# A change to a kernel

A Trainium2 kernel in Tile. Each change is traced through the code before it is run; then its result is given, and at the end why.

## The inputs

From the reference program:

~~~python
D_MODEL = 1024
BATCH = 1
SEQ = 512
DEPTH = 1
HEAD_DIM = 64
D_MIX = D_MODEL
GDN_HEADS = (D_MIX // 2) // HEAD_DIM
GDN_WIDTH = GDN_HEADS * HEAD_DIM
SWA_Q_HEADS = (D_MIX - GDN_WIDTH) // HEAD_DIM
SWA_KV_HEADS = 2
SWA_GROUP = SWA_Q_HEADS // SWA_KV_HEADS
SWA_WIDTH = SWA_Q_HEADS * HEAD_DIM
SWA_KV_WIDTH = SWA_KV_HEADS * HEAD_DIM
WINDOW = 128
CONV_WIDTH = 4
CHUNK = 64
D_FF = ((8 * D_MODEL // 3 + 255) // 256) * 256
PROJ_WIDTH = 4 * GDN_WIDTH + 2 * GDN_HEADS + SWA_WIDTH + 2 * SWA_KV_WIDTH
EPS = 1e-6
N_META = 16
N_BRANCH = 4
POOL_WINDOWS = (2, 4, 8, 16)
POOL_GROUP = 64
POOL_W = POOL_GROUP * 4
MLA_HEADS = 8
QK_NOPE = 64
QK_ROPE = 32
V_DIM = 64
Q_RANK = 256
KV_RANK = 128
ROPE_THETA = 10000.0
MLA_W = MLA_HEADS * V_DIM
Q_BLOCK = 128
CONF_W = 256
CONF_K = 31
SC_W = 256
SC_K = 3
IN_W = sum(IN_SPLITS)
_drawn_inputs = setup_inputs
def setup_inputs(seed=0):
    out = dict(first_inputs(seed))
    for name, value in second_inputs(seed + 1).items():
        if name != "x":
            out[name + "_2"] = value
    return out
def setup_inputs(seed=0):
    import zlib
    import numpy as np
    out = dict(_drawn_inputs(seed))
    spreads = {}
    factors = {'q_norm_w': 3.929,
     'k_norm_w': 4.373,
     'gate_bias_2': 8.0,
     'pool_scale_2': 19.297,
     'q_norm_g_2': 8.0,
     'kv_norm_g_2': 8.0,
     'conf_dw_b_2': 6.435,
     'conf_ln_g_2': 23.499,
     'conf_ln_b_2': 50.204,
     'sinks': 4.001}
    for name, (base, spread) in spreads.items():
        noise = np.random.default_rng([zlib.crc32(name.encode()), seed]).standard_normal(out[name].shape)
        drawn = base * np.exp(spread * noise) if base else spread * noise
        out[name] = __import__('jax').numpy.asarray(drawn.astype(out[name].dtype))
    for name, factor in factors.items():
        out[name] = (out[name] * factor).astype(out[name].dtype)
    return out
~~~

## The kernel

This version passes the check below. Parts that the changes do not touch are left out, as marked.

~~~python
from contextlib import ExitStack
import numpy as np
import concourse.bass as bass
import concourse.tile as tile
from concourse import mybir
F32 = mybir.dt.float32
F32R = mybir.dt.float32r
I32 = mybir.dt.int32
AF = mybir.ActivationFunctionType
ALU = mybir.AluOpType
AX = mybir.AxisListType
PSUM = bass.MemoryType.PSUM
P = 128
T = 512
D = 1024
KD = 8
NB = 4
NOSYNC = mybir.DependencyInfo(mybir.DependencyClass.NoSync, mybir.DependencyReason.DATA)
# ... lines 19 to 26 stand in the diff
OUT_AT = ("qkT", "Kt", "Z", "kT", "Vt", "Z")
FFN_W_AT = (0, 1, 5, 7)
STAT_AT = (2, 4)
HEADS_AT = (1, 2, 3, 5, 8, 11, 13, 15)
# ... lines 31 to 34 left out
Z2 = ("ckv", "cq", "ga", "a", "pv", "sc", "sx", "bg", "pg", "cg", "sg", "mg", "gl")
# ... lines 36 to 47 left out
for _n, _w in (("ident", 128), ("negq", 128), ("tri", 128), ("negm", 128), ("lev", 128), ("dist", 256),
# ... lines 49 to 73 left out
def _rope():
    inv = (1.0 / (10000.0 ** (np.arange(0, 32, 2, dtype=np.float32) / np.float32(32)))).astype(np.float32)
# ... lines 76 to 86 left out
def _pack(inp):
    f = {k: np.asarray(v) for k, v in inp.items()}
    def tiles(w, cols=None):
# ... lines 90 to 104 left out
    order = []
# ... lines 106 to 122 left out
    cs = lambda o, n: [r(o + P * i, o + P * i + P) for i in range(n)]
# ... lines 124 to 151 left out
    def put(n, m):
        v[:, VEC[n]:VEC[n] + m.shape[1]] = m
    put("c", cols(f["c"][0]))
    put("b_ada", cols(f["b_ada"][0]))
    put("norm1", cols(f["norm1_w"][0]))
    put("norm2", cols(f["norm2_w"][0]))
    put("pre", cols(f["pre_norm_g_2"][0]))
    cw = f["conv_w"][0][:, 0, :].reshape(4, 12, P)
    put("conv", cw.transpose(2, 1, 0).reshape(P, 48))
    two = lambda u: np.concatenate([u, u])[:, None]
    put("gdnw", two(f["gdn_norm_w"][0]))
    put("qw", two(f["q_norm_w"][0]))
    put("kw", two(f["k_norm_w"][0]))
    put("gbias", cols(f["gate_bias_2"][0]))
    put("pscale", cols(f["pool_scale_2"][0]))
    put("qg", cols(f["q_norm_g_2"][0]))
    put("kvg", cols(f["kv_norm_g_2"][0]))
    put("cdw", f["conf_dw_w_2"][0].reshape(31, 2, P).transpose(2, 1, 0).reshape(P, 62))
    put("cdb", cols(f["conf_dw_b_2"][0]))
    put("lng", cols(f["conf_ln_g_2"][0]))
    put("lnb", cols(f["conf_ln_b_2"][0]))
    put("scw", f["sc_dw_w_2"][0].reshape(3, 2, P).transpose(2, 1, 0).reshape(P, 6))
# ... lines 174 to 177 left out
class Halves:
    def __init__(self, a, b):
        self.t = (a, b)
    def __getitem__(self, idx):
        k = idx[1]
# ... lines 183 to 189 stand in the diff
    const = pool("const")
    res = pool("res")
    wp = pool("wp")
    hm = pool("hm")
    st = pool("st")
    ps = pool("ps", space=PSUM)
    banks = {"mm": (0, 1, 2, 3), "g": (4, 5), "sm": (6, 7), "inv": (0, 1, 2), "rec": (4,), "so": (5,),
             "swa": (3, 7), "po": (6,), "out": (0, 1, 2)}
    turns = {}
    def psum(stream="mm"):
        i = turns[stream] = turns.get(stream, -1) + 1
        t = banks[stream][i % len(banks[stream])]
        return ps.tile([P, 512], F32, tag=f"b{t}", name=f"ps_{stream}")
# ... lines 203 to 205 left out
    def xtile(k):
        return res.tile([P, T], F32, name=f"x{k}", tag=f"x{k}")
    xT = [xtile(k) for k in range(KD)]
    S.dma_start(out=vec, in_=A["vec"])
    for k in range(KD):
        nc.sync.dma_start(out=xT[k], in_=A["xT"][k])
# ... lines 212 to 216 left out
    G.memset(ones, 1.0)
    def vc(name, i=0):
        return vec[:, VEC[name] + i:VEC[name] + i + 1]
    def cc(name, w, o=0):
        if CST[name] < NCB:
            return cst[:, CST[name] + o:CST[name] + o + w]
        return csta[:, CST[name] - NCB + o:CST[name] - NCB + o + w]
    ident = cc("ident", P)
    def load_w(ap, split=True, n=8, eng=V, into=None):
        raw = wp.tile([P, 8, P], F32, tag="raw", name="raw", bufs=3)
# ... lines 227 to 230 left out
        S.activation(out=hi[:, 0:n, :], in_=raw[:, 0:n, :], func=AF.Copy)
        eng.tensor_tensor(out=lo[:, 0:n, :], in0=raw[:, 0:n, :], in1=hi[:, 0:n, :].bitcast(F32), op=ALU.subtract)
        return hi, lo
    def split(src, hi, lo, scale=None, eng=V):
        S.activation(out=hi, in_=src, func=AF.Copy, scale=1.0 if scale is None else scale)
# ... lines 236 to 240 left out
        S.activation(out=t, in_=t, func=AF.Copy, scale=s)
    def mm3(dst, w, wk, x, first=True, last=True):
# ... lines 243 to 249 left out
    S.activation(out=ct, in_=c0, func=AF.Tanh, scale=0.5)
    V.scalar_tensor_tensor(out=cact, in0=ct, scalar=1.0, in1=c0, op0=ALU.add, op1=ALU.mult)
    V.tensor_scalar(out=cact, in0=cact, scalar1=0.5, scalar2=None, op0=ALU.mult)
    mod = const.tile([P, 48], F32, name="mod")
    def gemv(how, acc, views, after=None):
        n = acc.shape[1]
        for k, src in enumerate(views):
            c = cact[:, k:k + 1]
            if how == "V":
                if k == 0:
                    ins = V.tensor_scalar(out=acc, in0=src, scalar1=c, scalar2=None, op0=ALU.mult)
                    if after is not None:
                        tc.add_manual_dep(ins.ins, after.ins.name, NOSYNC, reason="order")
# ... lines 263 to 266 left out
            else:
                S.activation(out=src, in_=src, func=AF.Copy, scale=c)
                G.tensor_tensor(out=acc, in0=acc, in1=src, op=ALU.add)
    early = []
    def early_slots():
        for tag, n in (("qkT", 8), ("Z", 8), ("Kt", 1), ("Vt", 1), ("kT", 4), ("qT", 4)):
            if n == 1:
                t = gp.tile([P, 4, T], F32, tag=tag, name="ada")
                early.extend(t[:, i, :] for i in range(4))
            else:
                early.extend(gp.tile([P, T], F32, tag=tag, name="ada", bufs=n) for _ in range(n))
    def ada1_load(k):
        raws = []
        for i in range(4):
            t = early.pop(0)
            nc.sync.dma_start(out=t, in_=A["ada1"][k, i])
            raws.append(t)
        return raws
    def adaln1(k, how, raws, after=None):
        views = [raws[kk // 2][:, kk % 2 * 2 * P:kk % 2 * 2 * P + 2 * P] for kk in range(KD)]
        pt = psum("sm")
        if how == "E":
# ... lines 289 to 292 left out
        else:
            acc = accp.tile([P, T], F32, tag="acc", name="acc", bufs=2)[:, 0:2 * P]
            gemv(how, acc, views, after)
# ... lines 296 to 302 stand in the diff
            raws = ring()
            w = 2 * T // len(raws)
            for n, raw in enumerate(raws):
                nc.sync.dma_start(out=raw, in_=src[:, n * w:(n + 1) * w])
# ... lines 307 to 312 stand in the diff
        c = 16 + 4 * g
        for j in range(4):
# ... lines 315 to 320 stand in the diff
        p_ = t.shape[0]
        yt = st.tile([P, 32], F32, tag="rsy" + sfx, name="rsy", bufs=2)
        zt = st.tile([P, 32], F32, tag="rsz" + sfx, name="rsz", bufs=2)
        y, z = yt[0:p_, 0:w], zt[0:p_, 0:w]
        V.tensor_scalar(out=y.bitcast(I32), in0=t.bitcast(I32), scalar1=1, scalar2=None, op0=ALU.logical_shift_right)
        V.tensor_scalar(out=y.bitcast(I32), in0=y.bitcast(I32), scalar1=-1.0, scalar2=float(0x5F3759DF),
                        op0=ALU.mult, op1=ALU.add)
# ... lines 328 to 331 left out
    def work(w=T):
        return st.tile([P, TM], F32, tag="work", name="work", bufs=4)[:, 0:w]
    def rms_stat(tiles, n, width=T, scratch=work):
        acc = st.tile([P, T], F32, tag="sqacc", name="sqacc")
        S.activation(out=acc[:, 0:width], in_=tiles[0], func=AF.Square)
# ... lines 337 to 341 left out
        pt = psum("sm")
        for b in range(nb):
            w = min(P, width - b * P)
            ins = E.matmul(pt[0:w, b:b + 1], acc[:, b * P:b * P + w], ones[:, 0:1], start=True, stop=True)
        w = min(P, width)
        rs = st.tile([P, NB], F32, tag="rs", name="rs", bufs=2)
        V.tensor_scalar(out=rs[0:w, 0:nb], in0=pt[0:w, 0:nb], scalar1=1.0 / n, scalar2=EPS, op0=ALU.mult, op1=ALU.add)
        rsqrt(rs[0:w, 0:nb], nb)
        return rs, ins
    def rms_spread(rs, width=T):
        bc = psum("g")
        for b in range(-(-width // P)):
            w = min(P, width - b * P)
            ins = E.matmul(bc[:, b * P:b * P + w], rs[0:w, b:b + 1].to_broadcast([w, P]), ident[0:w, 0:w],
                           start=True, stop=True)
        return bc, ins
    def rms_bc(tiles, n, width=T):
# ... lines 359 to 361 left out
        V.scalar_tensor_tensor(out=a, in0=mod[:, sc:sc + 1], scalar=1.0, in1=w, op0=ALU.add, op1=ALU.mult)
        t1 = work()
        V.tensor_tensor(out=t1, in0=xt, in1=bc, op=ALU.mult)
        S.activation(out=t1, in_=t1, func=AF.Identity, scale=a, bias=mod[:, sh:sh + 1])
        split(t1, hh, hl)
    gp = pool("gp")
    gs = pool("gs")
    sw = pool("sw")
    early_slots()
    raws, fw = [], []
    def first_w(i):
        if i == 0:
            raw = wp.tile([P, 8, P], F32, tag="raw", name="raw", bufs=3)[:, :, 0:64]
            nc.sync.dma_start(out=raw, in_=A["gab"])
            w = sw.tile([P, 8, 64], F32R, tag="sc", name="wgab", bufs=2)
# ... lines 377 to 381 left out
        raw = load_w(A["win"][FIRST[i] - 1], split=False)
# ... lines 383 to 413 left out
        for w, pt in zip(fw[1:], fp[1:]):
            mm3(pt, w, [k], [h[k]], first=k == 0, last=k == KD - 1)
    started = dict(zip(FIRST, fp))
    def spare_w(i):
        raw = load_w(A["win"][i - 1], split=False)
        parts = []
        for n in range(2):
            a_, b_ = [gp.tile([P, T], F32R, tag="qkT", name="wfirst", bufs=8) for _ in range(2)]
# ... lines 422 to 429 left out
        pt = psum()
        mm3(pt, w, range(KD), h)
        return pt
    def g2k(tag, bufs=1, dt=F32):
        return gp.tile([P, T], dt, tag=tag, name=tag, bufs=bufs)
# ... lines 435 to 437 left out
    pt = proj(0)
    gab = xtile(0)
    S.activation(out=gab[0:64, :], in_=pt[0:64, :], func=AF.Copy)
    pt = psum("sm")
# ... lines 442 to 446 left out
    S.activation(out=gsum, in_=ptv[:, :, 0:16], func=AF.Copy)
    V.tensor_tensor(out=gsum, in0=ptv[:, :, 32:48], in1=gsum, op=ALU.add)
    b8 = lambda ap: ap.rearrange("p (b h) -> p b h", b=NB)
    r8 = lambda ap: ap.rearrange("p (o h) -> p o h", o=1).to_broadcast([P, NB, 8])
    xa, mn, ea, z, z2, po, ga, beta = [sp[:, i, :] for i in range(8)]
    V.tensor_tensor(out=b8(xa), in0=gsum[:, :, 0:8], in1=r8(rows[:, 0:8]), op=ALU.add)
    S.activation(out=b8(beta), in_=gsum[:, :, 8:16], func=AF.Tanh, scale=0.5)
    V.tensor_scalar(out=beta, in0=beta, scalar1=0.5, scalar2=0.5, op0=ALU.mult, op1=ALU.add)
    V.tensor_scalar(out=mn, in0=xa, scalar1=-1.0, scalar2=None, op0=ALU.mult)
    V.tensor_tensor(out=mn, in0=mn, in1=xa, op=ALU.min)
    S.activation(out=ea, in_=mn, func=AF.Exp)
    V.tensor_scalar(out=z, in0=ea, scalar1=2.0, scalar2=None, op0=ALU.add)
    V.reciprocal(out=z, in_=z)
    V.tensor_tensor(out=z, in0=z, in1=ea, op=ALU.mult)
    V.tensor_tensor(out=z2, in0=z, in1=z, op=ALU.mult)
    V.tensor_scalar(out=po, in0=z2, scalar1=1.0 / 17, scalar2=None, op0=ALU.mult)
    for d in (15, 13, 11, 9, 7, 5, 3):
        V.scalar_tensor_tensor(out=po, in0=po, scalar=1.0 / d, in1=z2, op0=ALU.add, op1=ALU.mult)
    V.scalar_tensor_tensor(out=po, in0=po, scalar=1.0, in1=z, op0=ALU.add, op1=ALU.mult)
    V.tensor_scalar(out=xa, in0=xa, scalar1=0.0, scalar2=None, op0=ALU.max)
    V.scalar_tensor_tensor(out=po, in0=po, scalar=2.0, in1=xa, op0=ALU.mult, op1=ALU.add)
    al = gs.tile([P, 8], F32, name="al")
    S.activation(out=al, in_=rows[:, 8:16], func=AF.Exp)
    V.scalar_tensor_tensor(out=b8(ga), in0=b8(po), scalar=-1.0, in1=r8(al), op0=ALU.mult, op1=ALU.mult)
    pt = psum("sm")
    E.matmul(pt[:, 0:32], cc("tri", P), ga, start=True, stop=True)
    gcol = gs.tile([P, 32], F32, name="gcol")
    V.tensor_copy(out=gcol, in_=pt[:, 0:32])
    egc = gs.tile([P, 32], F32, name="egc")
    S.activation(out=egc, in_=gcol, func=AF.Exp)
    pt = psum("sm")
    E.matmul(pt[:, 0:32], ones, ga, start=True, stop=True)
    kdx = gs.tile([P, 32], F32, name="kdx")
    V.tensor_tensor(out=kdx, in0=pt[:, 0:32], in1=gcol, op=ALU.subtract)
    S.activation(out=kdx, in_=kdx, func=AF.Exp)
    dec = gs.tile([P, 4, 4], F32, name="dec")
    for e in range(2):
        S.activation(out=dec[64 * e:64 * e + 64, :, :].rearrange("p q b -> p b q"),
                     in_=pt[64 * e:64 * e + 64, 0:32].rearrange("p (b q e) -> p b q e", b=NB, e=2)[:, :, :, e], func=AF.Exp)
    pt = psum("sm")
    E.transpose(pt[0:32, 0:P], gcol, ident)
    grow = gs.tile([32, P], F32, name="grow")
    S.activation(out=grow, in_=pt[0:32, 0:P], func=AF.Copy)
    gdram = tc.dram_tile([32, P], F32, name="gdram")
    S.dma_start(out=gdram, in_=grow)
    Zf, Zi, qkT = {}, {}, {}
    for b in range(NB):
        for e in range(2):
            Zf[b, e] = gp.tile([P, T], F32, tag="Z", name="Z", bufs=8)
            nc.sync.dma_start(out=Zf[b, e].rearrange("p (q t) -> p q t", q=4),
                              in_=gdram.rearrange("(o b q e) t -> o b q e t", o=1, b=NB, e=2)[:, b, :, e, :].to_broadcast([P, 4, P]))
    hconv = const.tile([P, 48], F32, name="hconv")
    V.tensor_scalar(out=hconv, in0=vec[:, VEC["conv"]:VEC["conv"] + 48], scalar1=0.5, scalar2=None, op0=ALU.mult)
    turn = [0]
# ... lines 501 to 513 stand in the diff
        S.activation(out=th, in_=y, func=AF.Tanh)
        ins = V.scalar_tensor_tensor(out=dst, in0=th, scalar=1.0, in1=y, op0=ALU.add, op1=ALU.mult)
        for f in fill[0:FILL]:
            with tc.issue_after(ins.ins):
                f()
        del fill[0:FILL]
    def kstat(pt, dst, scale):
        sq = work()
        S.activation(out=sq, in_=pt, func=AF.Square)
        V.tensor_reduce(out=dst, in_=sq.rearrange("p (g d) -> p g d", d=64), axis=AX.X, op=ALU.add)
        V.tensor_scalar(out=dst, in0=dst, scalar1=scale, scalar2=EPS, op0=ALU.mult, op1=ALU.add)
        rsqrt(dst, 8)
    qT, kT = {}, {}
    rk = gs.tile([P, 3, NB * 8], F32, name="rk")
    Kt = gp.tile([P, 4, T], F32, tag="Kt", name="Kt")
    Vt = gp.tile([P, 4, T], F32, tag="Vt", name="Vt")
    gz = gp.tile([P, 4, T], F32, tag="gz", name="gz")
    rq = gs.tile([P, 3, NB * 8], F32, name="rq")
    x16 = gs.tile([P, T], F32, name="x16")
    tile_of = lambda kind, p: 1 + 6 * (p // 2) + 2 * kind + p % 2
    def head_sums(src, dst, p):
        pt = psum("g")
        tr4(src, pt)
        sq = work()
        S.activation(out=sq, in_=pt, func=AF.Square)
        V.tensor_reduce(out=dst.rearrange("p (b q e) -> p b q e", b=NB, e=2)[:, :, p, :],
# ... lines 540 to 542 left out
        kT[p] = g2k("kT", 4)
# ... lines 544 to 546 left out
        V.tensor_scalar(out=rk[:, 0, :], in0=rk[:, 0, :], scalar1=EPS, scalar2=None, op0=ALU.add)
        V.reciprocal(out=rk[:, 1, :], in_=rk[:, 0, :])
        V.tensor_tensor(out=rk[:, 1, :], in0=rk[:, 1, :], in1=beta, op=ALU.mult)
        V.tensor_copy(out=rk[:, 2, :], in_=rk[:, 0, :])
        rsqrt(rk[:, 2, :], 32)
        V.tensor_tensor(out=rk[:, 2, :], in0=rk[:, 2, :], in1=rk[:, 0, :], op=ALU.mult)
    def key_rows(p):
        pt = psum("g")
        for b in range(NB - 1):
            E.transpose(pt[:, b * P:(b + 1) * P], kT[p][:, b * P:(b + 1) * P], ident)
        w = (NB - 1) * P
        V.tensor_tensor(out=Kt[:, p, 0:w].rearrange("p (b e d) -> p b e d", e=2, d=64),
                        in0=pt[:, 0:w].rearrange("p (b e d) -> p b e d", e=2, d=64),
                        in1=kdx.rearrange("p (b q e o) -> p b q e o", b=NB, e=2, o=1)[:, 0:NB - 1, p, :, :]
                        .to_broadcast([P, NB - 1, 2, 64]), op=ALU.mult)
    def queries(p):
        qT[p] = g2k("qT", 4)
        conv_silu(tile_of(1, p), p, qT[p])
        head_sums(qT[p], rq[:, 0, :], p)
    def values(p):
        vT = xtile(6 + p % 2)
        conv_silu(tile_of(2, p), 8 + p, vT)
        pt = psum("g")
        tr4(vT, pt)
        V.tensor_tensor(out=Vt[:, p, :].rearrange("p (b e d) -> p b e d", e=2, d=64),
                        in0=pt.rearrange("p (b e d) -> p b e d", e=2, d=64),
                        in1=rk[:, 2, :].rearrange("p (b q e o) -> p b q e o", b=NB, e=2, o=1)[:, :, p, :, :]
                        .to_broadcast([P, NB, 2, 64]), op=ALU.mult)
    def a3(t):
        return t.rearrange("p (b t) -> p b t", b=NB)
    def bcm(ap):
# ... lines 578 to 589 stand in the diff
        def part(q):
            hd = b * 8 + 2 * q + e
            V.scalar_tensor_tensor(out=dt[:, q * P:(q + 1) * P], in0=gr[:, q * P:(q + 1) * P],
                                   scalar=gcol[:, hd:hd + 1], in1=cc("negm", P), op0=ALU.subtract, op1=ALU.add)
# ... lines 594 to 597 left out
    per_head = lambda t, n=16: t.rearrange("p (h o) -> p h o", o=1).to_broadcast([P, t.shape[1], n])
    per_row = lambda t, n=32: t.rearrange("p (o r) -> p o r", o=1).to_broadcast([P, n, t.shape[1]])
    def key_products(b, e):
        at = Zf[b, e]
        o, sl_ = 64 * e, slice(b * P, (b + 1) * P)
        kk = []
        def part(q):
            if q == 0:
                kk.append(psum("blk"))
                for i in range(4):
                    E.matmul(kk[0][:, i * P:(i + 1) * P], kT[i][o:o + 64, sl_], kT[i][o:o + 64, sl_], start=True, stop=True)
            c, hd = slice(q * P, (q + 1) * P), b * 8 + 2 * q + e
            V.scalar_tensor_tensor(out=at[:, c], in0=kk[0][:, c], scalar=rk[:, 1, hd:hd + 1], in1=qkT[b, e][:, c],
                                   op0=ALU.mult, op1=ALU.mult)
            if q == 3:
                for g in range(4):
                    w = slice(32 * g, 32 * g + 32)
                    S.activation(out=c32[0][w, b * 8 + e:b * 8 + 8:2, :], in_=a3(at)[w, :, w], func=AF.Copy)
        fill.extend(lambda q=q: part(q) for q in range(4))
    c32 = []
    def block_inverse():
        lo = gs.tile([P, T], F32R, tag="on", name="a16l")
        hi = gs.tile([P, T], F32R, tag="tt", name="a16h")
        av = c32[0][:, :, 0:16]
        V.tensor_scalar(out=av, in0=av, scalar1=cc("m2", 1), scalar2=None, op0=ALU.mult)
        V.scalar_tensor_tensor(out=av, in0=c32[0][:, :, 16:32], scalar=cc("m2", 1, 1), in1=av, op0=ALU.mult, op1=ALU.add)
        split(av, g16(hi), g16(lo))
        sel = [sw.tile([P, T], F32R, tag=t, name="sel", bufs=2 if t == "pT" else 1) for t in ("ksT", "Vs", "pT", "pT")]
        for j in range(4):
            G.tensor_tensor(out=a3(sel[j]), in0=bcm(cc("blk", P)),
                            in1=cc("m16", 16)[:, j:16:4].rearrange("p (j o) -> p j o", o=1).to_broadcast([P, 4, P]), op=ALU.mult)
        x = g16(x16)
        V.tensor_copy(out=x, in_=per_row(cc("m16", 16)))
        for j in range(15):
            n = 15 - j
            ne = n + n % 2
            pt = psum("blk")[:, 0:32 * ne]
            for i, w in enumerate((lo, hi)):
                E.matmul(pt, sel[j % 4][:, j // 4 * P:j // 4 * P + P], g16(w)[:, :, 16 - ne:16], start=i == 0, stop=i == 1)
            tmp = gs.tile([P, T], F32, tag="vn", name="tmp", bufs=2)[:, 0:32 * n].rearrange("p (h r) -> p h r", r=n)
# ... lines 638 to 702 stand in the diff
    h3 = lambda t: t.rearrange("p (h d) -> p h d", h=8)
    blk = lambda t, b, hd: t[b, hd % 2][:, hd // 2 * P:hd // 2 * P + P]
    def recur(b):
        s = slice(b * P, (b + 1) * P)
        St = states[-1]
        tt = gs.tile([P, 4, P], F32, tag="tt", name="tt")
        if b:
# ... lines 710 to 715 stand in the diff
        lo, hi = slice(0, 64), slice(64, P)
        half = lambda t, hd, r, c: t[b, hd % 2][r, hd // 2 * P + c.start:hd // 2 * P + c.stop]
        hs = lambda hd: slice(hd * 64, hd * 64 + 64)
        for hd in range(8):
# ... lines 720 to 733 stand in the diff
                o = 64 * (hd % 2)
                q = hd // 2
                E.matmul(pS[o:o + 64, q * 64:(q + 1) * 64], Kt[:, q, b * P + o:b * P + o + 64], vn[:, hd * 64:(hd + 1) * 64],
                         start=True, stop=True)
            Sn = gs.tile([P, 4, 64], F32, tag="St", name="St", bufs=3)
            psv = pS[:, 0:256].rearrange("p (q d) -> p q d", q=4)
            if b:
                V.tensor_tensor(out=Sn, in0=St, in1=dec[:, :, b:b + 1].to_broadcast([P, 4, 64]), op=ALU.mult)
                V.tensor_tensor(out=Sn, in0=Sn, in1=psv, op=ALU.add)
# ... lines 743 to 748 stand in the diff
        on = gs.tile([P, T], F32, tag="on", name="on")
        if b:
            state_product(on, qT, St, b, "so")
        po_ = psum("so")
        for hd in range(8):
            E.matmul(po_[:, hd * 64:(hd + 1) * 64], blk(qkT, b, hd), vn[:, hd * 64:(hd + 1) * 64], start=True, stop=True)
        if b:
            V.tensor_tensor(out=on, in0=on, in1=po_, op=ALU.add)
        else:
            S.activation(out=on, in_=po_, func=AF.Copy)
        sq = work()
        S.activation(out=sq, in_=on, func=AF.Square)
        f0 = gs.tile([P, 8], F32, tag="fs", name="fs", bufs=2)
        V.tensor_reduce(out=f0, in_=h3(sq), axis=AX.X, op=ALU.add)
        V.tensor_tensor(out=f0, in0=f0, in1=rq[:, 1, b * 8:b * 8 + 8], op=ALU.mult)
        V.tensor_scalar(out=f0, in0=f0, scalar1=EPS, scalar2=None, op0=ALU.add)
# ... lines 765 to 774 stand in the diff
        S.activation(out=th, in_=pt, func=AF.Tanh, scale=0.5)
        V.scalar_tensor_tensor(out=gz[:, p, :], in0=th, scalar=1.0, in1=pt, op0=ALU.add, op1=ALU.mult)
        G.tensor_scalar(out=gz[:, p, :], in0=gz[:, p, :], scalar1=hgw, scalar2=None, op0=ALU.mult)
    hgw = const.tile([P, 1], F32, name="hgw")
    V.tensor_scalar(out=hgw, in0=vc("gdnw"), scalar1=0.5, scalar2=None, op0=ALU.mult)
    qkw = const.tile([P, 1], F32, name="qkw")
    V.tensor_tensor(out=qkw, in0=vc("qw"), in1=vc("kw"), op=ALU.mult)
    ring2 = lambda: [sw.tile([P, 4, 256], F32, tag="sc", name="ada", bufs=2).rearrange("p a b -> p (a b)")]
    banks.update({"mm": (0, 1, 2), "blk": (3, 7), "sm": (6,)})
    keys(0)
    queries(0)
    adaln2(0, "A", ring2)
    for p in range(1, 4):
# ... lines 788 to 792 left out
        if p == ADA_AT[0]:
            adaln2(1, "A", ring2)
    key_scales()
    c32.append(sw.tile([P, 32, 32], F32, tag="sc", name="c32", bufs=2))
# ... lines 797 to 800 left out
    for n, f in enumerate(rest):
# ... lines 802 to 807 left out
        if n in ADA_AT[1]:
            adaln2(2 + ADA_AT[1].index(n), "A", ring2)
    for p in range(4):
        key_rows(p)
    V.tensor_scalar(out=rq[:, 0, :], in0=rq[:, 0, :], scalar1=EPS, scalar2=None, op0=ALU.add)
    rsqrt(rq[:, 0, :], 32)
    V.scalar_tensor_tensor(out=rq[:, 1, :], in0=rq[:, 0, :], scalar=1.0 / 4096, in1=rq[:, 0, :], op0=ALU.mult, op1=ALU.mult)
    V.tensor_scalar(out=rq[:, 2, :], in0=rq[:, 0, :], scalar1=0.125, scalar2=None, op0=ALU.mult)
    pt = proj(17)
    kraw = xtile(6)
    S.activation(out=kraw, in_=pt, func=AF.Copy)
    pt = psum("g")
    tr4(kraw, pt)
    rks = gs.tile([P, 8], F32, name="rks")
    kstat(pt, rks, 1.0 / 64)
    V.tensor_tensor(out=kraw.rearrange("p (g d) -> p g d", d=64), in0=pt.rearrange("p (g d) -> p g d", d=64),
                    in1=rks.rearrange("p (g o) -> p g o", o=1).to_broadcast([P, 8, 64]), op=ALU.mult)
    pt = psum("g")
    tr4(kraw, pt)
    ksT = sw.tile([P, T], F32, name="ksT")
    V.tensor_scalar(out=ksT, in0=pt, scalar1=qkw, scalar2=None, op0=ALU.mult)
    pt = proj(18)
    vraw = xtile(7)
    S.activation(out=vraw, in_=pt, func=AF.Copy)
    pt = psum("g")
    tr4(vraw, pt)
    Vs = sw.tile([P, T], F32, name="Vs")
# ... lines 835 to 841 stand in the diff
        qsT.append(t)
        pt = psum("g")
        tr4(t, pt)
# ... lines 845 to 852 stand in the diff
        sc = sw.tile([P, 4, 256], F32, tag="sc", name="sc", bufs=2)
        for jj in range(2):
            pp = psum("swa")
            for j in (2 * jj, 2 * jj + 1):
                f = (j % 2) * 256
                k0 = (b - 1) * P if b else 0
                E.matmul(pp[:, f + c0_:f + 256], qsT[j][o:o + 64, b * P:(b + 1) * P], ksT[o:o + 64, k0:(b + 1) * P],
                         start=True, stop=True)
            for j in (2 * jj, 2 * jj + 1):
                f = (j % 2) * 256
                V.scalar_tensor_tensor(out=sc[:, j, c0_:256], in0=pp[:, f + c0_:f + 256],
                                       scalar=rqs[:, j, b, kv:kv + 1], in1=cc("dist", 256 - c0_, c0_),
                                       op0=ALU.mult, op1=ALU.add)
        sm = gs.tile([P, 4, 4], F32, tag="smx", name="smx", bufs=2)
        mx, es, dn, nm = [sm[:, i, :] for i in range(4)]
        V.tensor_reduce(out=mx, in_=sc[:, :, c0_:256], axis=AX.X, op=ALU.max)
        V.tensor_tensor(out=mx, in0=mx, in1=cc("slope", 4, 4 * kv), op=ALU.mult)
        V.tensor_tensor(out=mx, in0=mx, in1=rows[:, 16 + 4 * kv:20 + 4 * kv], op=ALU.max)
        V.tensor_scalar(out=nm, in0=mx, scalar1=-1.0, scalar2=None, op0=ALU.mult)
        V.tensor_tensor(out=es, in0=rows[:, 16 + 4 * kv:20 + 4 * kv], in1=mx, op=ALU.subtract)
        S.activation(out=es, in_=es, func=AF.Exp)
        for j in range(4):
            S.activation(out=sc[:, j, c0_:256], in_=sc[:, j, c0_:256], func=AF.Exp, scale=2.0 ** -(4 * kv + j + 1),
                         bias=nm[:, j:j + 1], accum_out=dn[:, j:j + 1])
        V.tensor_tensor(out=dn, in0=dn, in1=es, op=ALU.add)
        V.reciprocal(out=dn, in_=dn)
        for j in range(4):
# ... lines 880 to 925 stand in the diff
    def mixed_split(c):
        for k in (4, 5, 6, 7, 0, 1, 2, 3):
            split((qsT[k - 4] if k >= 4 else gz[:, k, :])[:, c], mixed[k][0][:, c], mixed[k][1][:, c])
    def old_slots(tag):
        if tag in ("Kt", "Vt", "gz"):
            t = gp.tile([P, 4, T], F32R, tag=tag, name="kept")
            return [t[:, i, :] for i in range(4)]
        if tag == "sc":
            ts = [sw.tile([P, 4, 256], F32R, tag=tag, name="kept", bufs=2).rearrange("p a b -> p (a b)") for _ in range(2)]
            return [t[:, i * T:(i + 1) * T] for t in ts for i in range(2)]
        return [gp.tile([P, T], F32R, tag=tag, name="kept", bufs=4 if tag in ("kT", "qT") else 8) for _ in range(4)]
    def kept_w(ap, tag):
        raw = load_w(ap, split=False)
        t = old_slots(tag)
        for n in range(2):
            split(raw[:, 4 * n:4 * n + 4, :].rearrange("p a b -> p (a b)"), t[2 * n], t[2 * n + 1])
        return Halves(t[0], t[2]), Halves(t[1], t[3])
    wout = {}
    def out_proj(c, also=()):
        for n, m in enumerate((4, 5, 6, 7, 0, 1, 2, 3)):
            if m not in wout:
                wout[m] = load_w(A["wout"][m]) if n < 2 else kept_w(A["wout"][m], OUT_AT[n - 2])
# ... lines 948 to 961 left out
    V.scalar_tensor_tensor(out=a2, in0=mod[:, 32:40], scalar=1.0, in1=vec[:, VEC["norm2"]:VEC["norm2"] + KD],
                           op0=ALU.add, op1=ALU.mult)
# ... lines 964 to 972 left out
        return rms_stat([x[:, c] for x in xT], D, 256, lambda: sw.tile([P, T], F32, tag="pT", name="sq", bufs=2))
# ... lines 974 to 988 left out
    rs, ins = half_stat(HALF[1])
    with tc.issue_after(ins.ins):
        first_half(2, HALF[0])
    bc, ins = rms_spread(rs, 256)
# ... lines 993 to 1002 left out
    for j in range(NF):
# ... lines 1004 to 1013 left out
        S.activation(out=th, in_=pg, func=AF.Tanh, scale=0.5)
        fa = ff.tile([P, T], F32, tag="fa", name="fa", bufs=2)
        V.scalar_tensor_tensor(out=fa, in0=th, scalar=1.0, in1=pg, op0=ALU.add, op1=ALU.mult)
        V.tensor_tensor(out=fa, in0=fa, in1=pu, op=ALU.mult)
        ah = ff.tile([P, T], F32R, tag=f"ah{j}", name=f"ah{j}")
        al_ = ff.tile([P, T], F32R, tag=f"al{j}", name=f"al{j}")
        split(fa, ah, al_, scale=0.5)
# ... lines 1021 to 1024 left out
        if j in (8, 12):
            adaln2(6 + (j == 12), "V", lambda: [ff.tile([P, T], F32, tag=late.pop(), name="ada") for _ in range(2)])
    for m in range(KD):
        pt = psum()
# ... lines 1029 to 1032 left out
        V.scalar_tensor_tensor(out=xT[m], in0=pt, scalar=mod[:, 40 + m:41 + m], in1=xT[m], op0=ALU.mult, op1=ALU.add)
# ... lines 1034 to 1084 left out
    def znorm(name, i, dst, full=False):
        for pt, c in zproj(name, i, full):
            d = dst[:, c] if full else dst
            ins = V.tensor_tensor(out=d, in0=pt, in1=rstd[:, c], op=ALU.mult)
# ... lines 1089 to 1092 left out
    def zsilu(name, i, dst=None):
# ... lines 1094 to 1097 left out
        dst = z if dst is None else dst
# ... lines 1099 to 1133 left out
    raw = load_w(A["win2"][0], split=False)
# ... lines 1135 to 1146 left out
    NK = 2
# ... lines 1148 to 1154 left out
    raw = load_w(A["wukv"], split=False).rearrange("p a b -> p (a b)")
# ... lines 1156 to 1243 left out
    def short_conv(i):
# ... lines 1245 to 1250 left out
        wj = lambda j: vc("scw", 3 * i + j)
# ... lines 1252 to 1293 left out
    def mla_head(hd):
        if hd % 4 == 0:
            raw = load_w(A["wuq"][hd // 4], split=False)
# ... lines 1297 to 1308 left out
        kb = hd % NK
# ... lines 1310 to 1344 left out
        po_ = psum("o")
        for b in range(NB + 1):
            nk = NM if b == 0 else P
            i0 = max(b - 1, 0)
# ... lines 1349 to 1432 left out
    for k in range(KD):
        raw = wp.tile([P, 8, P], F32, tag="raw", name="raw", bufs=3)
# ... lines 1435 to 1443 left out
    for b in range(NB):
# ... lines 1445 to 1447 left out
        for n in range(2):
# ... lines 1449 to 1454 left out
            pp = sa.tile([P, T], F32, tag=("ph", "pl")[n], name="pp", bufs=2)
            pts.append(pp)
            for c in (slice(0, T),) if n == 0 or b < NB - 1 else (slice(0, 256), slice(256, T)):
                po_ = psum()[:, 0:c.stop - c.start]
# ... lines 1459 to 1496 left out
~~~

## The check

Each version is built for the chip and then run in the instruction-level simulator with its race detector on. The run must end, and the outputs must be finite and agree with the reference within bounds. A version can fail by a data race, a semaphore race, a deadlock, NaN or inf, wrong values, a read of memory that it has not written, or a refusal by the build. The simulator fills memory that was never written with NaN and refuses most reads of bytes that still belong to an earlier tile. Tile gives a tile its slot at its first write; tiles of one tag take their slots in the order in which the code first writes them, while other ready work may be reordered; a deadlock over slots is found when the kernel is built.

## Change 1, to the kernel above

~~~diff
--- before.py
+++ after.py
@@ -19,8 +19,13 @@
 FIRST = (0, 1, 2, 7)
 SPARE = (3, 8)
 ADA_ON = "VAEVAVEV"
-ADA_AT = (2, (3, 4), (3, 6))
-TURNS = (0, 0, 1, 1, 0, 2, 1, 2, 3, 2, 3, 3)
+ADA_AT = (2, (3, 4))
+DENSE = ("Q0", "i0", "Q1", "i0", "Q2", "i0", "Q3", "i0", "z0", "i0", "z1", "d0", "z2", "z3")
+CHAIN = ("r0", "i1", "s", "a4", "r0", "i1", "s", "r0", "i1", "s", "r0", "i1", "s", "s", "r1", "i1",
+         "s", "r1", "d1", "s", "s", "r1", "o0", "i2", "s", "r1", "i2", "s", "s", "r1", "i2", "s",
+         "r2", "i2", "s", "a4", "i2", "s", "a5", "o0", "r2", "d2", "s", "r2", "o1", "s", "i3", "r2",
+         "i3", "s", "r2", "i3", "s", "r3", "i3", "s", "a5", "i3", "s", "o1", "r3", "d3", "s", "r3",
+         "o2", "s", "r3", "s", "o2", "s", "o3", "o3")
 FILL = 8
 TAPS = 2
 INV_AT = 3
@@ -183,7 +188,19 @@
         return self.t[k // 4][:, k % 4 * P:k % 4 * P + P]
 def build(ctx, tc, A, out):
     nc = tc.nc
-    V, S, G, E = nc.vector, nc.scalar, nc.gpsimd, nc.tensor
+    V, S, G = nc.vector, nc.scalar, nc.gpsimd
+    class Ordered:
+        strict, last = False, None
+        def put(self, ins):
+            if self.strict and self.last is not None:
+                tc.add_manual_dep(ins.ins, self.last.ins.name, NOSYNC, reason="order")
+            self.last = ins
+            return ins
+        def matmul(self, *a, **k):
+            return self.put(nc.tensor.matmul(*a, **k))
+        def transpose(self, *a, **k):
+            return self.put(nc.tensor.transpose(*a, **k))
+    E = Ordered()
     scope = [ctx]
     def pool(name, bufs=1, **kw):
         return scope[0].enter_context(tc.tile_pool(name=name, bufs=bufs, **kw))
@@ -296,7 +313,7 @@
             for j in range(2):
                 E.matmul(pt[:, j:j + 1], acc[:, j * P:(j + 1) * P], ones[:, 0:1], start=True, stop=True)
         V.tensor_tensor(out=mod[:, k:k + 9:8], in0=pt[:, 0:2], in1=vec[:, VEC["b_ada"] + k:VEC["b_ada"] + k + 9:8], op=ALU.add)
-    def adaln2(g, how, ring):
+    def adaln2_steps(g, how, ring):
         views = []
         for i in range(4):
             src = A["ada2"][g, i].rearrange("p a b -> p (a b)")
@@ -307,6 +324,7 @@
                 views += [raw[:, j:j + T] for j in range(0, w, T)]
         acc = accp.tile([P, T], F32, tag="acc", name="acc", bufs=2)
         gemv(how, acc, views)
+        yield
         pt = psum("sm")
         for j in range(4):
             E.transpose(pt[:, j * P:(j + 1) * P], acc[:, j * P:(j + 1) * P], ident)
@@ -315,6 +333,10 @@
             S.activation(out=acc[:, j * P:(j + 1) * P], in_=pt[:, j * P:(j + 1) * P], func=AF.Copy,
                          accum_out=mod[:, c + j:c + j + 1])
         V.tensor_tensor(out=mod[:, c:c + 4], in0=mod[:, c:c + 4], in1=vec[:, VEC["b_ada"] + c:VEC["b_ada"] + c + 4], op=ALU.add)
+        yield
+    def adaln2(g, how, ring):
+        for _ in adaln2_steps(g, how, ring):
+            pass
     accp = pool("accp", 2)
     last_rs = [None]
     def rsqrt(t, w, sfx=""):
@@ -501,13 +523,11 @@
     fill = []
     def conv_silu(i, ct_, dst):
         pt = proj(i)
-        raw = xtile(turn[0] % 2)
-        S.activation(out=raw, in_=pt, func=AF.Copy)
         y = xtile(2 + turn[0] % 2)
         wj = lambda j: hconv[:, ct_ * 4 + j:ct_ * 4 + j + 1]
         S.activation(out=y, in_=pt, func=AF.Copy, scale=wj(3))
         for j in (1, 2, 3):
-            V.scalar_tensor_tensor(out=y[:, j:T], in0=raw[:, 0:T - j], scalar=wj(3 - j), in1=y[:, j:T],
+            V.scalar_tensor_tensor(out=y[:, j:T], in0=pt[:, 0:T - j], scalar=wj(3 - j), in1=y[:, j:T],
                                    op0=ALU.mult, op1=ALU.add)
         th = xtile(4 + turn[0] % 2)
         turn[0] += 1
@@ -578,12 +598,6 @@
         return ap.rearrange("p (o t) -> p o t", o=1).to_broadcast([P, NB, P])
     def htile(tag):
         return hm.tile([P, TM], F32, tag=tag, name=tag)[:, 0:T]
-    rot = {"n": 0}
-    def tmp_tile(b):
-        if b == 0:
-            return work()
-        rot["n"] += 1
-        return htile(f"l{4 + rot['n'] % 4}")
     def decay(b, e):
         dt = qkT[b, e] = g2k("qkT", 8)
         gr = Zf[b, e]
@@ -638,65 +652,74 @@
             V.tensor_tensor(out=tmp, in0=pt.rearrange("p (h r) -> p h r", r=ne)[:, :, ne - n:ne],
                             in1=x[:, :, j:j + 1].to_broadcast([P, 32, n]), op=ALU.mult)
             V.tensor_tensor(out=x[:, :, j + 1:16], in0=x[:, :, j + 1:16], in1=tmp, op=ALU.subtract)
+    stream_of = lambda b: "sm" if b == 0 else "inv"
+    def decayed(b):
+        s = slice(b * P, (b + 1) * P)
+        qk = [psum(stream_of(b)) for _ in range(2)]
+        for q in range(4):
+            for e in range(2):
+                o = 64 * e
+                E.matmul(qk[e][:, q * P:(q + 1) * P], kT[q][o:o + 64, s], qT[q][o:o + 64, s], start=True, stop=True)
+        for e in range(2):
+            V.tensor_tensor(out=qkT[b, e], in0=qk[e], in1=qkT[b, e], op=ALU.mult)
     def inverse(b):
-        at, x = {}, {}
-        s = slice(b * P, (b + 1) * P)
-        cs = [slice(q * P, (q + 1) * P) for q in range(4)]
+        at = {}
+        stream = stream_of(b)
+        ends = (slice(0, 64), slice(64, P))
+        def products(dst, left, right):
+            for q in range(4):
+                for r in ends:
+                    c = slice(q * P + r.start, q * P + r.stop)
+                    E.matmul(dst[r, c], left[r, c], right[r, c], start=True, stop=True)
+        zs = ([xtile(6 + e) for e in range(2)] if b == 0 else [htile(f"h{2 + e}") for e in range(2)] if b == 1 else
+              [htile(f"h{e}") for e in range(2)] if b == 2 else [gp.tile([P, T], F32, tag="Z", name="Z", bufs=8) for _ in range(2)])
+        x = ([gs.tile([P, T], F32, tag="vn", name="x", bufs=2) for _ in range(2)] if b == 0 else
+             [htile(("h6", "h7", "l0", "l1", "l2", "l3")[2 * b - 2 + e]) for e in range(2)])
         for e in range(2):
-            i = 2 * (b % 2) + e
-            o = 64 * e
-            dt = qkT[b, e]
             at[e] = Zf[b, e]
-            z = Zi[b, e] = (xtile(6 + e) if b == 0 else htile(f"h{i}") if b == 1 else
-                            htile(f"h{e}") if b == 2 else gp.tile([P, T], F32, tag="Z", name="Z", bufs=8))
+            z = Zi[b, e] = zs[e]
             xb = x16.rearrange("p (b q e o r) -> p b q e o r", b=NB, e=2, o=1, r=16)[:, b, :, e, :, :].to_broadcast([P, 4, 8, 16])
             G.tensor_tensor(out=z.rearrange("p (q k r) -> p q k r", q=4, r=16), in0=xb,
                             in1=cc("blk", P).rearrange("p (a k r) -> p a k r", a=1, r=16).to_broadcast([P, 4, 8, 16]), op=ALU.mult)
-            x[e] = (gs.tile([P, T], F32, tag="vn", name="x", bufs=2) if b == 0 else
-                    htile(f"h{4 + i}" if b < 2 else f"l{i}"))
             V.transpose(out=x[e], in_=z)
-            qk = psum("g" if b == 0 else "inv")
-            for q in range(4):
-                E.matmul(qk[:, cs[q]], kT[q][o:o + 64, s], qT[q][o:o + 64, s], start=True, stop=True)
-            V.tensor_tensor(out=dt, in0=qk, in1=dt, op=ALU.mult)
         yield
+        pp, pj = [psum(stream) for _ in range(2)], []
+        for e in range(2):
+            products(pp[e], at[e], x[e])
+            pj.append(work())
+            for r in ends:
+                V.tensor_tensor(out=a3(pj[e])[r, :, r], in0=a3(pp[e])[r, :, r],
+                                in1=bcm(cc("lev", P))[r, :, r], op=ALU.mult)
+        yield
+        pz = [psum(stream) for _ in range(2)]
         for e in range(2):
             z = Zi[b, e]
-            pp = psum("g" if b == 0 else "inv")
-            for c in cs:
-                E.matmul(pp[:, c], at[e][:, c], x[e][:, c], start=True, stop=True)
-            pj = tmp_tile(b)
-            V.tensor_tensor(out=a3(pj), in0=a3(pp), in1=bcm(cc("lev", P)), op=ALU.mult)
-            pz = psum("g" if b == 0 else "inv")
-            for c in cs:
-                E.matmul(pz[:, c], pj[:, c], z[:, c], start=True, stop=True)
-            V.tensor_tensor(out=z, in0=z, in1=pz, op=ALU.subtract)
+            products(pz[e], pj[e], z)
+            for r in ends:
+                V.tensor_tensor(out=a3(z)[r, :, r], in0=a3(z)[r, :, r], in1=a3(pz[e])[r, :, r], op=ALU.subtract)
             V.transpose(out=x[e], in_=z)
         yield
+        pp = [psum(stream) for _ in range(2)]
+        for e in range(2):
+            products(pp[e], at[e], x[e])
+            for o in (0, 64):
+                S.activation(out=a3(blank[e])[o + 32:o + 64, :, o:o + 32], in_=a3(pp[e])[o + 32:o + 64, :, o:o + 32], func=AF.Copy)
+        yield
+        pz = [psum(stream) for _ in range(2)]
         for e in range(2):
             z = a3(Zi[b, e])
-            pp = psum("g" if b == 0 else "inv")
-            for c in cs:
-                E.matmul(pp[:, c], at[e][:, c], x[e][:, c], start=True, stop=True)
-            pj = blank[e]
+            products(pz[e], blank[e], Zi[b, e])
             for o in (0, 64):
-                S.activation(out=a3(pj)[o + 32:o + 64, :, o:o + 32], in_=a3(pp)[o + 32:o + 64, :, o:o + 32], func=AF.Copy)
-            pz = psum("g" if b == 0 else "inv")
-            for c in cs:
-                E.matmul(pz[:, c], pj[:, c], Zi[b, e][:, c], start=True, stop=True)
-            for o in (0, 64):
-                S.activation(out=z[o:o + 32, :, o + 32:o + 64], in_=a3(pz)[o:o + 32, :, o + 32:o + 64], func=AF.Copy, scale=-1.0)
+                S.activation(out=z[o:o + 32, :, o + 32:o + 64], in_=a3(pz[e])[o:o + 32, :, o + 32:o + 64], func=AF.Copy, scale=-1.0)
+        yield
     def state_product(dst, xT_, St, b, stream):
-        d4 = dst.rearrange("p (q e d) -> p q e d", q=4, e=2)
-        g4 = egc[:, b * 8:b * 8 + 8].rearrange("p (q e) -> p q e", q=4)
+        pk = psum(stream).rearrange("p (e q d) -> p q e d", e=2, q=4)
+        g4 = egc[:, b * 8:b * 8 + 8].rearrange("p (q e o) -> p q e o", q=4, o=1)
         for e in range(2):
             o = 64 * e
-            pk = psum(stream)
             for q in range(4):
-                E.matmul(pk[:, q * 64:(q + 1) * 64], xT_[q][o:o + 64, b * P:(b + 1) * P], St[o:o + 64, q, :],
-                         start=True, stop=True)
-            V.tensor_tensor(out=d4[:, :, e, :], in0=pk[:, 0:256].rearrange("p (q d) -> p q d", q=4),
-                            in1=g4[:, :, e:e + 1].to_broadcast([P, 4, 64]), op=ALU.mult)
+                E.matmul(pk[:, q, e, :], xT_[q][o:o + 64, b * P:(b + 1) * P], St[o:o + 64, q, :], start=True, stop=True)
+        V.tensor_tensor(out=dst.rearrange("p (q e d) -> p q e d", q=4, e=2), in0=pk, in1=g4.to_broadcast([P, 4, 2, 64]), op=ALU.mult)
     states = [None]
     vns = [None] * NB
     hcol = lambda t: t.rearrange("p (h o) -> p h o", o=1).to_broadcast([P, 8, 64])
@@ -710,6 +733,7 @@
             state_product(tt.rearrange("p q w -> p (q w)"), kT, St, b, "rec")
             V.tensor_tensor(out=tt, in0=Vt[:, :, s], in1=tt, op=ALU.subtract)
             src = tt
+            yield
         else:
             src = Vt[:, :, s]
         px = psum("rec")
@@ -720,14 +744,17 @@
             E.matmul(px[lo, hs(hd)], half(Zi, hd, lo, lo), src[lo, hd // 2, hs(hd % 2)], start=True, stop=True)
         x1 = work()[lo, :]
         S.activation(out=x1, in_=px[lo, :], func=AF.Copy)
-        pa = psum("inv")
+        yield
+        pa = psum("rec")
         for hd in range(8):
             E.matmul(pa[hi, hs(hd)], half(Zf, hd, lo, hi), x1[:, hs(hd)], start=True, stop=True)
         V.tensor_tensor(out=tt[hi], in0=src[hi], in1=pa[hi, :].rearrange("p (q w) -> p q w", q=4), op=ALU.subtract)
+        yield
         for hd in range(8):
             E.matmul(px[hi, hs(hd)], half(Zi, hd, hi, hi), tt[hi, hd // 2, hs(hd % 2)], start=True, stop=True)
         vn = vns[b] = gs.tile([P, T], F32, tag="vn", name="vn", bufs=2)
         V.tensor_tensor(out=h3(vn), in0=h3(px), in1=hcol(rk[:, 1, b * 8:b * 8 + 8]), op=ALU.mult)
+        yield
         if b < NB - 1:
             pS = psum("rec")
             for hd in range(8):
@@ -743,6 +770,7 @@
             else:
                 V.tensor_copy(out=Sn, in_=psv)
             states.append(Sn)
+            yield
     def outputs(b):
         s = slice(b * P, (b + 1) * P)
         St, vn = states[b], vns[b]
@@ -765,10 +793,12 @@
         rsqrt(f0, 8, "s")
         V.tensor_tensor(out=f0, in0=f0, in1=rq[:, 2, b * 8:b * 8 + 8], op=ALU.mult)
         V.tensor_tensor(out=h3(on), in0=h3(on), in1=hcol(f0), op=ALU.mult)
+        yield
         pt = psum("so")
         for q in range(4):
             E.transpose(pt[:, q * P:(q + 1) * P], on[:, q * P:(q + 1) * P], ident)
         V.tensor_tensor(out=gz[:, :, s], in0=pt.rearrange("p (q t) -> p q t", q=4), in1=gz[:, :, s], op=ALU.mult)
+        yield
     def gate_z(p):
         pt = proj(13 + p)
         th = xtile(4 + p % 2)
@@ -835,7 +865,7 @@
     S.activation(out=Vs, in_=pt, func=AF.Copy)
     qsT = []
     rqs = sw.tile([P, 4, NB, 2], F32, name="rqs")
-    for j in range(4):
+    def swa_query(j):
         pt = proj(19 + j)
         t = xtile(j)
         S.activation(out=t, in_=pt, func=AF.Copy)
@@ -845,8 +875,6 @@
         kstat(pt, rqs[:, j, :, :].rearrange("p b e -> p (b e)"), 1.0 / 64)
         isl = cc("islope", 5, j)[:, 0:5:4].rearrange("p (o e) -> p o e", o=1).to_broadcast([P, NB, 2])
         V.tensor_tensor(out=rqs[:, j, :, :], in0=rqs[:, j, :, :], in1=isl, op=ALU.mult)
-    for p in range(4):
-        gate_z(p)
     def swa_scores(b, kv):
         o = 64 * kv
         c0_ = 0 if b else P
@@ -880,46 +908,63 @@
             scale_by(sc[:, j, c0_:256], dn[:, j:j + 1])
         return sc
     swa_po = [None]
-    def swa_values(b, kv, sc):
-        o = 64 * kv
-        if kv == 0:
-            swa_po[0] = psum("po")
-        po_ = swa_po[0]
-        kbs = (0, 1) if b else (1,)
-        for kb in kbs:
-            pp = psum("swa")
-            for j in range(4):
-                E.transpose(pp[:, j * P:(j + 1) * P], sc[:, j, kb * P:(kb + 1) * P], ident)
-            pT = sw.tile([P, T], F32, tag="pT", name="pT", bufs=2)
-            S.activation(out=pT, in_=pp, func=AF.Copy)
-            kblk = b - 1 + kb
-            E.matmul(po_[o:o + 64, :], Vs[:, kblk * P + o:kblk * P + o + 64], pT, start=kb == kbs[0], stop=kb == 1)
-        if kv == 1:
-            for j in range(4):
-                S.activation(out=qsT[j][:, b * P:(b + 1) * P], in_=po_[:, j * P:(j + 1) * P], func=AF.Copy)
-    swa_units = [(b, kv) for b in range(NB) for kv in range(2)]
-    swa_sc = []
-    def swa_step(n):
-        if n < len(swa_units):
-            swa_sc.append(swa_scores(*swa_units[n]))
-        if n:
-            swa_values(*swa_units[n - 1], swa_sc[n - 1])
+    def swa_steps():
+        units = [(b, kv) for b in range(NB) for kv in range(2)]
+        ready = [swa_scores(*units[0])]
+        yield
+        for n, (b, kv) in enumerate(units):
+            if n + 1 < len(units):
+                ready.append(swa_scores(*units[n + 1]))
+                yield
+            o, sc, pT = 64 * kv, ready[n], []
+            kbs = (0, 1) if b else (1,)
+            for kb in kbs:
+                pp = psum("swa")
+                for j in range(4):
+                    E.transpose(pp[:, j * P:(j + 1) * P], sc[:, j, kb * P:(kb + 1) * P], ident)
+                pT.append(sw.tile([P, T], F32, tag="pT", name="pT", bufs=2))
+                S.activation(out=pT[-1], in_=pp, func=AF.Copy)
+            yield
+            if kv == 0:
+                swa_po[0] = psum("po")
+            po_ = swa_po[0]
+            for kb, t in zip(kbs, pT):
+                kblk = b - 1 + kb
+                E.matmul(po_[o:o + 64, :], Vs[:, kblk * P + o:kblk * P + o + 64], t, start=kb == kbs[0], stop=kb == 1)
+            if kv == 1:
+                for j in range(4):
+                    S.activation(out=qsT[j][:, b * P:(b + 1) * P], in_=po_[:, j * P:(j + 1) * P], func=AF.Copy)
+            yield
     blank = [accp.tile([P, T], F32, tag="acct", name="blank", bufs=2) for _ in range(2)]
     for t in blank:
         G.memset(t, 0.0)
     steps = [inverse(b) for b in range(NB)]
     ring_x = lambda: [xtile(4), xtile(5)]
-    for n, b in enumerate(TURNS):
-        if n <= len(swa_units):
-            swa_step(n)
-        if n in ADA_AT[2]:
-            adaln2(2 + len(ADA_AT[1]) + ADA_AT[2].index(n), "A", ring_x)
-        with tc.high_priority(offset=1000):
-            done = next(steps[b], "done") == "done"
-        if done:
-            for f in (recur, outputs):
-                with tc.high_priority(offset=1000):
-                    f(b)
+    running = {("s", 0): swa_steps()}
+    for g in (4, 5):
+        running["a", g] = adaln2_steps(g, "A", ring_x)
+    for b in range(NB):
+        running["i", b], running["r", b], running["o", b] = steps[b], recur(b), outputs(b)
+    def step(name):
+        kind, i = name[0], int(name[1:] or 0)
+        if kind == "Q":
+            swa_query(i)
+        elif kind == "z":
+            gate_z(i)
+        else:
+            with tc.high_priority(offset={"r": 2000, "s": 0, "a": 0}.get(kind, 1000)):
+                if kind == "d":
+                    decayed(i)
+                else:
+                    next(running[kind, i], None)
+    banks["sm"] = (6, 7)
+    for name in DENSE:
+        step(name)
+    banks.update({"inv": (0, 1), "rec": (4, 5), "so": (2,), "sm": (6,)})
+    E.strict, E.last = True, None
+    for name in CHAIN:
+        step(name)
+    E.strict = False
     mixed = [(hm.tile([P, TM], F32R, tag=f"h{p}", name="mh")[:, 0:T], hm.tile([P, TM], F32R, tag=f"l{p}", name="ml")[:, 0:T])
              for p in range(8)]
     HALF = (slice(0, 256), slice(256, T))
~~~

### Trace

1. The hunks in order.
- `ADA_AT` loses its third entry; `TURNS` gives way to the step lists `DENSE` and `CHAIN`.
- `E` becomes `Ordered`, which adds NoSync edges between TensorE instructions while `strict` is set.
- `adaln2` becomes the generator `adaln2_steps`, two yields; stream "sm", tag "acc".
- `conv_silu` drops `raw`; the taps read `pt` in PSUM.
- `tmp_tile` goes (tags l4..l7).
- `decayed(b)` is split out. `inverse(b)` uses `products` on 64×64 diagonal blocks, new tags for `zs` and `x`, `pj` from `work()`, five yields.
- `state_product` uses one PSUM tile viewed `p (e q d)` in place of one tile per `e`.
- `recur`: `pa` moves from "inv" to "rec"; yields. `outputs`: yields.
- `swa_query`, `gate_z` and `swa_steps` become steps; banks inv (0,1), rec (4,5), so (2,), sm (6,7) then (6,).

2. `conv_silu`. In `in0=pt[:, 0:T - j]` with `in1=y[:, j:T]`, one tensor input is PSUM and the other SBUF, which is legal for VectorE; `wj` is a pointer scalar. ScalarE also reads `pt` for `y`, and the first tap reads that `y`, so VectorE follows ScalarE on the bank. The values equal those of the copy.

3. Step counts. `inverse` has five yields; i0 appears five times in `DENSE`, and i1, i2, i3 five times each in `CHAIN`. `recur(0)` has four yields and four r0; `recur(1)` and `recur(2)` have five and five; `recur(3)` has four yields but only three r3. Is work lost? The names after "o1" read "r3","d3","s","r3","o2","s","r3", and an earlier "r3" stands after the fifth r2. Recount of r2: "r2" at the start of the third line, after "o0", after "d2","s", at the end of that line, and after "i3","s": five. The r3 count is one plus three, four. `swa_steps` needs 1 + 7×3 + 2 = 24; the four lines hold 6, 6 (s after r1, d1 twice, i2 twice, last: 1+2+1+2+1 = 7 on recount), 4, 4 and 3, total 6+7+4+4+3 = 24. o0..o3, a4, a5 appear twice each. All counts match.

4. Read order in the chain. r1's first step reads `states[-1]`, set by the fourth r0, which precedes it. Its second step reads `Zi[1]`; the fifth i1 stands just before it. The same holds for r2 after the fifth i2 and r3 after the fifth i3. `decayed` must come after decay and before `outputs(b)`: d0 in `DENSE`, d1 before o1, d2 before o2, d3 before o3. o0's second step multiplies `gz`, written by z0..z3 in `DENSE`.

5. `products`. For `r = 0:64` the operands start at partition 0 and the output is `dst[0:64, q*128:q*128+64]`; for `r = 64:128` operands start at 64 and the output is `dst[64:128, ...]`. Two row tiles write one bank, but quadrants 0,1 against quadrants 2,3, so no bank × quadrant is shared. Every matmul has `start=True, stop=True`, so cleared bits cost nothing. The readers take only `[r, :, r]`, or `[o + 32:o + 64, :, o:o + 32]` and `[o:o + 32, :, o + 32:o + 64]`, all inside written blocks. `pj` is written on `[r, :, r]` and read as `left[r, c]` on the same blocks, so no unwritten byte is read.

6. `decayed`. `qk` holds two tiles, one per `e`: banks 6 and 7 for b=0, banks 0 and 1 later. Row tile 0 writes `qk[0]`, row tile 64 writes `qk[1]`, hence separate banks.

7. `pa = psum("rec")`. With rec (4,5), b=0 runs px→4, pa→5, pS→4; `px` is last read by `vn` before `pS` is written. For b=1: pk→5, px→4, pa→5, pS→4; b=2 repeats this, and b=3 ends with pa→5. `px` and `pa` never share a tag, so the live `px` does not block `pa`.

8. Bank 6 in `CHAIN`, shared by "sm" and "po". The po tile is first written at s4 (unit 0 values) and released at s7 (unit 1 values); then s10 to s13, s16 to s19, s22 to s24. The second a4 follows s14 and precedes s15: free. The second a5 follows s18 by count: line three ends at s17, line four has s18, s19 after "r3","i3", then "a5". Recount: "i3","s"(18),"r2","i3","s"(19),"r3","i3","s"(20),"a5". It lies after s19 and before s22, so the slot is free.

9. Tag "vn", two slots: `x` of b=0 fills both and is last read in the third i0 product step, inside `DENSE`. `vns[0]` is released by the first o0, which precedes `vns[2]`; `vns[1]` by the first o1, before `vns[3]`. Tag "Z" for b=3 needs `Zf[0,*]` released, which r0's second step does. Tags h0..h3 and x6, x7 depend on last readers in lines left out.

10. `state_product`. The tile is 512 columns, viewed as e=2, q=4, d=64, so `pk[:, q, e, :]` is columns e*256 + q*64 onward, on all 128 partitions since the stationary operand has 128 columns. First call, first r1, bank 5: e=0, q=0..3 read `kT[q][0:64]` and `St[0:64]` and write columns 0..255; e=1 read partitions 64..127 and write columns 256..511. The fourth matmul belongs to row tile 0, the fifth to row tile 64. Both write bank 5, quadrants 0 to 3.

11. What orders the fourth and fifth? The removed code put `pk = psum(stream)` inside the `e` loop with a one-bank stream, so the second tile waited for the VectorE read of the first. That wait is gone; the single `V.tensor_tensor` follows all eight matmuls. `Ordered.put` adds only a `NOSYNC` edge, which fixes queue order and carries no semaphore. The Trainium skill, TensorE: Matmul & The Clock Gate, states that matmuls on different row groups start in order but run concurrently, a few nanoseconds apart. The Trainium skill, PSUM — Partial Sum Buffer, states that two TensorE writes from different row tiles into one bank × quadrant collide, and that software must synchronise them; disjoint columns do not separate engines within a bank. Tile gives two TensorE instructions queue order only. All operands are ready before the first matmul, so no incidental wait falls between the two. The result is an unordered pair of writes in one bank, repeated for r2, r3 (bank 5) and o1..o3 (bank 2).

12. Weighing. The counts, operand rules and slot rotations of steps 2 to 9 close, apart from hm and x tags whose readers are left out; a slot deadlock there is possible but not shown. The conflict of step 11 is present on every schedule, first at the opening r1 step. The forecast is a PSUM bank conflict in `state_product`, reported as a data race.

Verdict before the run: it fails with a data race (chance of passing: 22 in 100).

### Result

The version failed with a data race.

~~~text
PsumBankConflict: PSUM bank conflict (core 0): PE WRITE(ps_rec_2397) and the earlier PE WRITE(ps_rec_2397) both use PSUM bank 7, partitions 0-31, and nothing orders them: the earlier instruction is PE instruction #942 and engine PE is only synchronized with PE instructions through #917. PSUM collision: two Tensor Engine matmuls from different row tiles (stationary operands at SBUF partitions 0 and 64, tiling mode 64x128) write the same PSUM bank quadrant (partitions 0-127 and 0-127) without ordering. The PE array runs different row tiles of one tiling mode concurrently; on trn2 this is NRT error 1004 (PSUM_COLLISION) at 4 or more fp32 columns per matmul and silently wrong sums at 1-2 columns.
Prior Instruction I-2401 :  PE Matmult out=[dt.float32@ps_rec_2397_set+192:[[512, 128], [1, 64]]] in=[dt.float32@St_2342_set+192:[[256, 64], [1, 64]], dt.float32@kT_843_set+128:[[512, 64], [1, 128]]] start_tensor_calc=True stop_tensor_calc=True tile_size=(64, 128) tile_position=(0, 0) 
Current Instruction I-2402 :  PE Matmult out=[dt.float32@ps_rec_2397_set+256:[[512, 128], [1, 64]]] in=[dt.float32@St_2342_set+16384:[[256, 64], [1, 64]], dt.float32@kT_654_set+32896:[[512, 64], [1, 128]]] start_tensor_calc=True stop_tensor_calc=True tile_size=(64, 128) tile_position=(64, 0) 
~~~

## Trying a fix

Step 11 found it: I-2401, column 192, and I-2402, column 256, are its fourth and fifth matmuls; bank 7 is the physical bank. PE #942 lies beyond #917. Each `e` needs its own tile and read, also in "so"; other printed row-tile pairs are separated.

~~~diff
--- before.py
+++ after.py
@@ -714,11 +714,14 @@
         yield
     def state_product(dst, xT_, St, b, stream):
-        pk = psum(stream).rearrange("p (e q d) -> p q e d", e=2, q=4)
-        g4 = egc[:, b * 8:b * 8 + 8].rearrange("p (q e o) -> p q e o", q=4, o=1)
+        d4 = dst.rearrange("p (q e d) -> p q e d", q=4, e=2)
+        g4 = egc[:, b * 8:b * 8 + 8].rearrange("p (q e) -> p q e", q=4)
         for e in range(2):
             o = 64 * e
+            pk = psum(stream)
             for q in range(4):
-                E.matmul(pk[:, q, e, :], xT_[q][o:o + 64, b * P:(b + 1) * P], St[o:o + 64, q, :], start=True, stop=True)
-        V.tensor_tensor(out=dst.rearrange("p (q e d) -> p q e d", q=4, e=2), in0=pk, in1=g4.to_broadcast([P, 4, 2, 64]), op=ALU.mult)
+                E.matmul(pk[:, q * 64:(q + 1) * 64], xT_[q][o:o + 64, b * P:(b + 1) * P], St[o:o + 64, q, :],
+                         start=True, stop=True)
+            V.tensor_tensor(out=d4[:, :, e, :], in0=pk[:, 0:256].rearrange("p (q d) -> p q d", q=4),
+                            in1=g4[:, :, e:e + 1].to_broadcast([P, 4, 64]), op=ALU.mult)
     states = [None]
     vns = [None] * NB
~~~

In "rec" the two tiles take banks 4 and 5; in "so" the second waits for VectorE to read the first from bank 2. From b=1 on, "rec" takes one tile more per block, yet `px` and `pa` still alternate. The extra wait under the strict queue order forms no cycle, since that read needs only earlier matmuls. A fault later in the chain, hidden until now, is the remaining risk. Chance of passing: 85 in 100.

The patched version passed the check.

The run confirms the cause and the patch: the bank conflict is gone and no second fault showed; the patched version was not run on a chip. The patch cures the fault, since each row tile has its own tile and a semaphore wait orders any two that share a bank. It gives up the merged read in `state_product`, and in "so" the second four matmuls wait for VectorE. No other place to mend shows.

## Why change 1 failed

The rule that decides is the one that step 11 takes from the Trainium skill, PSUM — Partial Sum Buffer: different row tiles may not write one bank × quadrant without synchronisation. On trn2 the failing version would be harmed: at 64 columns per matmul, message and skill page both give error 1004.

The trace in hindsight. Steps 10 and 11 decided it. Step 11's "r2, r3 (bank 5)" holds as a tag: recur(0..2) take 3+4+4 tiles, so r2's `pk` has index 7 and r3's has index 11, both tag b5. Step 8's "s16 to s19" and "s22" hold; its places for a4 and a5 are false: the second a4 follows s13, not s14, line three ends at s16, and the second a5 follows s19 but precedes s20. Both still come after a po tile's last read, so the slot is free. Step 1's "new tags for `zs` and `x`" is false: both keep, for every `b`, the tags that the removed code gave them. Step 3's counts of "s" for the first and fourth lines are false: the five lines of `CHAIN` hold 5, 7, 4, 5 and 3, and the total of 24 is right. Step 9 rested on left-out readers of h0..h3, x6 and x7. The failing version built and ran, and the patched version passed, which settles step 12's slot-deadlock doubt.

To carry over. When several matmuls are merged into one PSUM tile, check the start partition of each one's operands: matmuls of one tiling mode from different row tiles, here those at partitions 0 and 64, that write the same quadrants need separate banks, or a semaphore wait or an explicit drain between them, since a NoSync edge gives only queue order.
